# A change to a kernel

A Trainium2 kernel in raw Bass. Each change is traced through the code before it is run; then its result is given, and at the end why.

## The inputs

From the reference program:

~~~python
D_MODEL = 1024
BATCH = 1
SEQ = 256
DEPTH = 2
N_A_LAYERS = DEPTH // 2
N_B_LAYERS = DEPTH - N_A_LAYERS
LRU_WIDTH = D_MODEL * 3 // 2
LRU_BLOCKS = 16
LRU_BLOCK_W = LRU_WIDTH // LRU_BLOCKS
CONV_WIDTH = 4
LRU_C = 8.0
N_Q_HEADS = 16
N_KV_HEADS = 2
GROUP = N_Q_HEADS // N_KV_HEADS
HEAD_DIM = 64
ATT_WIDTH = N_Q_HEADS * HEAD_DIM
WINDOW = 128
BLOCK = 128
EPS = 1e-6
DEPTH_2 = 1
N_HEADS_MOBA = 8
N_HEADS_SB = 8
D_MOBA = N_HEADS_MOBA * HEAD_DIM
D_SB = N_HEADS_SB * HEAD_DIM
MOBA_BLOCK = 256
MOBA_TOP_K = 3
Q_CHUNK = 128
ROPE_THETA = 500000.0
ROPE_DIM = HEAD_DIM // 4
D_FF = 2816
FFN_RES = 0.5
D_IN = 3 * D_MOBA + 3 * D_SB + 2 * D_MODEL
NEG = -1e30
_drawn_inputs = setup_inputs
def setup_inputs(seed=0):
    out = dict(first_inputs(seed))
    for name, value in second_inputs(seed + 1).items():
        if name != "x":
            out[name + "_2"] = value
    return out
def setup_inputs(seed=0):
    import zlib
    import numpy as np
    out = dict(_drawn_inputs(seed))
    spreads = {}
    factors = {'a_norm_g': 5.197,
     'a_gate_r_b': 8.0,
     'a_gate_i_b': 8.0,
     'kv_norm_g': 8.0,
     'k_norm_g': 8.0,
     'b_norm_g': 8.0,
     'q_norm_g': 8.0,
     'sinks': 41.343,
     'ffn1_norm_2': 21.744,
     'mix_norm_2': 21.824,
     'b_gate_2': 200.0,
     'ffn2_norm_2': 23.864}
    for name, (base, spread) in spreads.items():
        noise = np.random.default_rng([zlib.crc32(name.encode()), seed]).standard_normal(out[name].shape)
        drawn = base * np.exp(spread * noise) if base else spread * noise
        out[name] = __import__('jax').numpy.asarray(drawn.astype(out[name].dtype))
    for name, factor in factors.items():
        out[name] = (out[name] * factor).astype(out[name].dtype)
    return out
~~~

## The kernel

This version passes the check below. Parts that the changes do not touch are left out, as marked.

~~~python
from contextlib import ExitStack
import numpy as np
import concourse.bass as bass
from concourse import mybir
F32 = mybir.dt.float32
F32R = mybir.dt.float32r
# ... lines 7 to 12 stand in the diff
D = 1024
KD = D // P
LRU = 1536
LT = LRU // P
LB = 96
LG = 4
CONV = 4
LRU_C = 8.0
HD = 64
# ... lines 22 to 26 left out
SCALE = HD ** -0.5
FFN_RES = 0.5
SLOPES = [float(np.float32(2.0 ** (-8.0 * (h + 1) / NQ))) for h in range(NQ)]
SC = T + P
BIG = 1e30
TWO_PI = 2.0 * np.pi
ROUND = 1.5 * 2.0 ** 23
TURN_1 = 6.28125
TURN_2 = float(np.float32(np.round((TWO_PI - TURN_1) * 2.0 ** 19) / 2.0 ** 19))
TURN_PARTS = [TURN_1, TURN_2, TWO_PI - TURN_1 - TURN_2]
PI_LOW = float(np.nextafter(np.float32(np.pi), np.float32(0)))
HALF = 4 * T
RING = 4
# ... lines 40 to 43 left out
C_X, C_G, C_AO, C_KV, C_Q, C_BG, C_BO, C_F1, C_D1 = 0, 6, 12, 18, 19, 23, 27, 31, 53
C_MIX, C_BR, C_WO, C_F2, C_D2, C_END = 64, 84, 88, 92, 114, 125
STOP = 9
LIMITS = {1: C_KV, 2: C_F1, 3: C_MIX, 4: C_F2, 5: C_END, 9: C_END}
H_RI = [8, 12, 16, 18]
def half_of(chunk):
    return 2 * chunk + 2 * sum(h <= 2 * chunk + 2 * g for g, h in enumerate(H_RI))
SPLIT_BY_DVE = range(24, 30)
CONV_W, CONV_B, BR, BI, LAM = 0, 48, 60, 72, 84
# ... lines 53 to 63 stand in the diff
LAG = 4
def swa_bank(s):
    return 0 if s == 2 else 4 + s % 2
def mix_bank(c):
    return 7 if c == 2 else 4 + c % 2
def constants():
    c = np.zeros((P, N_CONST), np.float32)
    p = np.arange(P)[:, None]
    j = np.arange(P)[None, :]
    c[:, IDENT:IDENT + P] = p == j
    same = p // HD == j // HD
# ... lines 75 to 82 stand in the diff
    c[:, CMASK:CMASK + T] = np.where(dist >= 0, 0.0, -BIG)
# ... lines 84 to 91 stand in the diff
        freq[0, h * HD:h * HD + 8] = half
        freq[0, h * HD + 8:h * HD + 16] = half
    return c, freq
def build(nc, I, out):
    ctx = ExitStack()
    with ctx:
        def sb(name, shape, dt=F32):
            return ctx.enter_context(nc.sbuf_tensor(name, shape, dt))
        def sem(name):
            return ctx.enter_context(nc.semaphore(name))
        stage = sb("stage", [P, 2, 2, HALF])
        w_hi = sb("w_hi", [P, RING, HALF], F32R)
        w_lo = sb("w_lo", [P, RING, HALF], F32R)
        gate_st = sb("gate_st", [P, 2, 2, GATE_COLS])
        xres = sb("xres", [P, KD, T])
        a_hi = sb("a_hi", [P, 30, T], F32R)
        a_lo = sb("a_lo", [P, 30, T], F32R)
        arena = sb("arena", [P, 62, T])
        rows_n = sb("rows_n", [KD, P])
        rows_a = sb("rows_a", [ROWS_A, P])
        rows_b = sb("rows_b", [ROWS_B, P])
        par_n = sb("par_n", [P, KD])
        par_a = sb("par_a", [P, ROWS_A])
        par_b = sb("par_b", [P, ROWS_B])
        con = sb("con", [P, N_CONST])
        ones = sb("ones", [P, P])
        eps = sb("eps", [P, 1])
        pos = sb("pos", [P, T], I32)
        sink = sb("sink", [P, NQ])
        cosine = sb("cosine", [P, T])
        sine = sb("sine", [P, T])
        half_pi = sb("half_pi", [P, 1])
        q_gain = sb("q_gain", [P, 1])
        lam = sb("lam", [P, 8, LT])
        n_ms = sb("n_ms", [P, TB])
# ... lines 127 to 134 stand in the diff
        esink = sb("esink", [P, 2 * (NQ + NH)])
        rden = sb("rden", [P, 2 * (NQ + NH)])
        bank = [ctx.enter_context(nc.psum_tensor(f"bank{b}", [P, 512], F32)) for b in range(8)]
        def tiles(t, n=1):
            return arena[:, t:t + n, :].rearrange("p t n -> p (t n)")
        flat = arena[:, :, :].rearrange("p t n -> p (t n)")
        SQ, XNF = 24, 32
        XB, GATE, RR, II, AA = 0, 12, 24, 36, 48
        gate_hi = tiles(AA, 14).rearrange("p (g w n) -> p g w n", g=2, w=2)
        x_in, con_in = sem("x_in"), sem("con_in")
        rows_n_in, rows_a_in, rows_b_in = sem("rows_n_in"), sem("rows_a_in"), sem("rows_b_in")
        pos_in, sink_in, id_in = sem("pos_in"), sem("sink_in"), sem("id_in")
        stage_in = [sem(f"stage_in{q}") for q in range(4)]
        gate_in = [sem("gate_in0"), sem("gate_in1")]
        set_done = sem("set_done")
        hi_done, w_done, ring_free = sem("hi_done"), sem("w_done"), sem("ring_free")
        acc_done, x_ready, sq_ready, ms_ready = sem("acc_done"), sem("x_ready"), sem("sq_ready"), sem("ms_ready")
        std_ready, rstd_ready, rb_ready, rb_sb = sem("std_ready"), sem("rstd_ready"), sem("rb_ready"), sem("rb_sb")
        xn_ready, xh_ready, xl_ready = sem("xn_ready"), sem("xh_ready"), sem("xl_ready")
        par_t, par_ready, lam_e, lam_step, lam_ready = (
            sem(n) for n in ("par_t", "par_ready", "lam_e", "lam_step", "lam_ready"))
        conv_b, conv_s, conv_x, xbh, xbl = sem("conv_b"), sem("conv_s"), sem("conv_x"), sem("xbh"), sem("xbl")
        ri_sig = sem("ri_sig")
        lru_a, lru_t, lru_aa, lru_m, lru_s, lru_bx, lru_b, lru_h, lru_silu = (
            sem(n) for n in ("lru_a", "lru_t", "lru_aa", "lru_m", "lru_s", "lru_bx", "lru_b", "lru_h", "lru_silu"))
# ... lines 160 to 170 stand in the diff
        ff_g, ff_u, m_val = sem("ff_g"), sem("ff_u"), sem("m_val")
        silu_b, yb_f, yb_hi, yb_lo = sem("silu_b"), sem("yb_f"), sem("yb_hi"), sem("yb_lo")
        ff_silu, ff_f, ff_hi, ff_lo = sem("ff_silu"), sem("ff_f"), sem("ff_hi"), sem("ff_lo")
        trig_s, trig_r, trig_abs, trig_ready = sem("trig_s"), sem("trig_r"), sem("trig_abs"), sem("trig_ready")
        m_raw, rope_p, rope_a, rope_done = sem("m_raw"), sem("rope_p"), sem("rope_a"), sem("rope_done")
        z_done, z_sb, sb_abs, sb_exp, sb_ln, sp_done, c_done, d_done, w_exp = (
            sem(n) for n in ("z_done", "z_sb", "sb_abs", "sb_exp", "sb_ln", "sp_done", "c_done", "d_done", "w_exp"))
        ym_hi, ym_lo, g_sig = sem("ym_hi"), sem("ym_lo"), sem("g_sig")
        br_done, mg_a, mg_b, mg_f, mg_hi, mg_lo = (
            sem(n) for n in ("br_done", "mg_a", "mg_b", "mg_f", "mg_hi", "mg_lo"))
        fin_t, fin_a, fin_d, out_done = sem("fin_t"), sem("fin_a"), sem("fin_d"), sem("out_done")
        def source(n):
# ... lines 183 to 185 left out
            chunk = next(c for c in range(C_END) if half_of(c) == n - n % 2)
# ... lines 187 to 193 left out
            return flat[:, at:at + SC]
        def dist_bias(n):
            return tiles(53 + n % 6)
        def stick_z(n):
            return flat[:, 48 * T + (n % 6) * SC:48 * T + (n % 6 + 1) * SC]
        def stick_sp(n):
# ... lines 200 to 206 stand in the diff
        @block.sync
        def _(sp):
            sp.dma_start(ident, I["constants"][:, IDENT:IDENT + P]).then_inc(id_in, 16)
            sp.dma_start(rows_n[:, :], I["a_norm_g"].rearrange("o (k p) -> (o k) p", p=P)).then_inc(rows_n_in, 16)
            xt = I["x"].rearrange("o (b p) d -> p (o b) d", p=P)
            sp.dma_start(tiles(0, 8).rearrange("p (b d) -> p b d", b=TB), xt).then_inc(x_in, 16)
            def load(chunk, src, first=None):
                n = src.shape[1] // 2
                for h in range(2):
                    if first is not None:
                        sp.wait_ge(w_done, first + h)
                    sp.dma_start(stage[:, chunk % 2, h, :].rearrange("p (b n) -> p b n", b=n),
                                 src[:, h * n:(h + 1) * n, :]).then_inc(stage_in[2 * (chunk % 2) + h], 16)
# ... lines 220 to 223 left out
            def split(chunk):
                return half_of(chunk) + 1
# ... lines 226 to 248 left out
            if STOP >= 2:
                stream(C_KV, 1, lambda j: col(I["w_kv"], j))
# ... lines 251 to 274 left out
        def _(pool):
            pool.memset(ones[:, :], 1.0).then_inc(set_done, 1)
            pool.memset(eps[:, :], EPS).then_inc(set_done, 1)
            pool.memset(half_pi[:, :], float(np.pi / 2)).then_inc(set_done, 1)
# ... lines 279 to 294 left out
            for h in range(2):
                pool.dma_start(rows_b[K_G:K_G + 1, h * HD:(h + 1) * HD], I["k_norm_g"].rearrange("(o d) -> o d", o=1))\
                    .then_inc(rows_b_in, 16)
                pool.dma_start(rows_b[Q_G:Q_G + 1, h * HD:(h + 1) * HD], I["q_norm_g"]).then_inc(rows_b_in, 16)
            pool.dma_start(rows_b[FREQ:FREQ + 1, :], I["freq"]).then_inc(rows_b_in, 16)
            pool.dma_start(con[:, P:N_CONST], I["constants"][:, P:N_CONST]).then_inc(con_in, 16)
            pool.dma_start(pos[:, :], I["positions_2"].to_broadcast([P, T])).then_inc(pos_in, 16)
            pool.dma_start(sink[:, :], I["sinks"].to_broadcast([P, NQ])).then_inc(sink_in, 16)
# ... lines 303 to 319 left out
            def square_sums(n):
# ... lines 321 to 324 left out
                def plus(a, b, w):
                    pool.tensor_tensor(tiles(SQ + a, w), tiles(SQ + a, w), tiles(SQ + b, w), ALU.add).then_inc(sq_add, 1)
# ... lines 327 to 337 left out
                pool.tensor_tensor(tiles(SQ), tiles(SQ), tiles(SQ + 1), ALU.add).then_inc(sq_sum, 1)
# ... lines 339 to 347 left out
            pool.wait_ge(hn_done, 1)
# ... lines 349 to 366 left out
        def _(pe):
            SPLIT = ((w_hi, a_hi), (w_hi, a_lo), (w_lo, a_hi))
            def passes(dst, slot, c, k, start, stop):
                for n, (w, a) in enumerate(SPLIT):
                    mm = pe.matmul(dst, w[:, slot, c:c + P],
# ... lines 372 to 374 left out
            def by_token(dst, slot, c, n, k, tb, start, stop):
                for i, (w, a) in enumerate(SPLIT):
                    mm = pe.matmul(dst, a[:, k, tb * P:(tb + 1) * P], w[:, slot, c:c + n],
                                   start=start and i == 0, stop=stop and i == 2, skip_group_check=True)
                return mm
            def col_half(chunk, h, b, first_tile=0, normed=None, ready=None, token=False):
                half = half_of(chunk) + h
                pe.wait_ge(w_done, half + 1 if ready is None else ready)
                for kk in range(4):
                    k = 4 * h + kk
                    if normed is not None:
                        pe.wait_ge(xl_ready, KD * normed + k + 1)
                    if token:
                        for tb in range(TB):
                            mm = by_token(bank[b][:, tb * T:(tb + 1) * T], half % RING, kk * T, T,
                                          first_tile + k, tb, k == 0 and tb == 0, k == KD - 1)
                        continue
                    for m in range(2):
                        mm = passes(bank[b][:, m * T:(m + 1) * T], half % RING, kk * T + m * P,
                                    first_tile + k, k == 0 and m == 0, k == KD - 1)
                mm.then_inc(ring_free, 1)
# ... lines 396 to 398 left out
            def row_half(chunk, h, k, acc=(0, 1, 2, 3), first=False, last=None, ready=None, later=None):
                half = half_of(chunk) + h
                pe.wait_ge(w_done, half + 1 if ready is None else ready)
                for m in range(KD):
                    if later is not None and m == KD // 2:
                        pe.wait_ge(*later)
                    mm = passes(bank[acc[m // 2]][:, (m % 2) * T:(m % 2 + 1) * T], half % RING, m * P, k,
                                first and m % 2 == 0, last is not None)
                    if last is not None and m in (1, 3, 5):
                        mm.then_inc(last, 1)
                mm.then_inc(ring_free, 1)
            def mean_squares(n, b):
                pe.wait_ge(sq_sum, n)
                for tb in range(TB):
                    mm = pe.matmul(bank[b][:, tb:tb + 1], tiles(SQ)[:, tb * P:(tb + 1) * P], ones[:, 0:1],
                                   start=True, stop=True)
                mm.then_inc(ms_ready, 1)
            def roots(n, b):
                pe.wait_ge(rstd_ready, n + 1)
                for tb in range(TB):
                    mm = pe.matmul(bank[b][:, tb * P:(tb + 1) * P], n_rstd[:, tb:tb + 1].to_broadcast([P, P]),
                                   ident, start=True, stop=True)
                mm.then_inc(rb_ready, 1)
            pe.wait_ge(id_in, 16)
            pe.wait_ge(rows_n_in, 16)
            pe.transpose(bank[5][:, 0:KD], rows_n[:, :], con[0:KD, IDENT:IDENT + KD]).then_inc(par_t, 1)
            pe.wait_ge(x_in, 16)
            xtok = tiles(0, 8).rearrange("p (b d) -> p b d", b=TB)
            for m in range(KD):
                for tb in range(TB):
                    c = (m % 2) * T + tb * P
                    mm = pe.transpose(bank[m // 2][:, c:c + P], xtok[:, tb, m * P:(m + 1) * P], ident)
                if m % 2:
                    mm.then_inc(acc_done, 1)
            roots(0, 6)
            def gates(g):
                banks = ((0, 1, 2), (3, 6, 7))[g % 2]
                for w in range(2):
# ... lines 437 to 445 left out
                    for k, m, c in GATE_TILES:
                        q = 3 * w + m
                        done[m] += 1
                        mm = passes(bank[banks[q // 2]][:, (q % 2) * T:(q % 2 + 1) * T], half % RING, c, 8 + 3 * g + k,
                                    done[m] == 1 and q % 2 == 0, done[m] == (2, 3, 2)[m])
                    mm.then_inc(ring_free, 1)
            for c in range(6):
# ... lines 453 to 456 left out
                col_chunk(C_X + c, 4 + c % 2, normed=0)
                if c == 0:
                    pe.wait_ge(rows_a_in, 16 * 5)
                    pe.transpose(bank[3][:, 0:ROWS_A], rows_a[:, :], con[0:ROWS_A, IDENT:IDENT + ROWS_A])\
# ... lines 461 to 466 left out
            for c in range(6):
# ... lines 468 to 472 left out
                if c == 2:
                    pe.wait_ge(ri_sig, 2 * LG)
                    pe.wait_ge(rows_b_in, 16 * 12)
                    pe.transpose(bank[6][:, 0:ROWS_B], rows_b[:, :], con[0:ROWS_B, IDENT:IDENT + ROWS_B])\
                        .then_inc(par_t, 1)
            for c in range(6):
                for h in range(2):
                    pe.wait_ge(y_lo, (2 * c + h) // 3 + 1)
                    row_half(C_AO + c, h, 8 + 2 * c + h, first=c == 0 and h == 0,
# ... lines 482 to 533 stand in the diff
                if n >= 2:
                    pe.wait_ge(s_max, 2 * (n - 1))
                r = slice(hrow * HD, (hrow + 1) * HD)
                s = bank[n % 2]
                pe.matmul(s[:, 0:P], q[r, t * T:t * T + P], k[r, 0:P], start=True, stop=True)
                pe.matmul(s[:, P:SC], q[r, t * T + P:(t + 1) * T], k[r, 0:T], start=True, stop=True)\
                    .then_inc(s_done, 1)
            def turn(n):
# ... lines 542 to 545 left out
                for c in range(3):
                    mm = pe.transpose(bank[2 + n % 2][:, c * P:(c + 1) * P], p[:, c * P:(c + 1) * P], ident)
                mm.then_inc(t_done, 1)
            def values(n, o, v, w):
                r = (n % 2) * HD
                dst = bank[o][r:r + HD, (n // 2 % 2) * T:(n // 2 % 2 + 1) * T]
                pe.matmul(dst, v[0], w[:, 0:T], start=True, stop=False, skip_group_check=True)
                pe.matmul(dst[:, P:T], v[1], w[:, T:SC], start=False, stop=True, skip_group_check=True)\
                    .then_inc(o_done, 1)
            def gated_out(c, h):
                if c == 0 and h == 0:
                    pe.wait_ge(s_max, 2 * NQ)
                if h == 0:
# ... lines 559 to 567 stand in the diff
                if LAG <= r < NQ + LAG:
                    turn(r - LAG)
                if r >= LAG + 2:
                    n = r - LAG - 2
                    pe.wait_ge(t_out, n + 1)
                    if n == 0:
                        pe.wait_ge(hn_done, 5)
                    if n % 4 == 0 and n >= 8:
                        pe.wait_ge(o_out, n // 4 - 1)
                    kv = n // 8 * HD
                    values(n, 6 + (n // 4) % 2, [vt[:, tb * P + kv:tb * P + kv + HD] for tb in range(TB)], prob_t(n))
# ... lines 579 to 587 stand in the diff
                gated_out(*divmod(j, 2))
            if STOP < 3:
                return
            def ffn(n, c_pair, c_down, normed):
                first = n * (FT // 2)
                def pair(j, i=0, normed=None):
                    if j >= 2:
                        pe.wait_ge(ff_u, first + j - 1 + i * 2)
                    for u in range(2):
                        for h in range(2):
                            half = half_of(c_pair) + 4 * j + 2 * u + h
                            col_half(c_pair + u, h, 6 - 2 * (j % 2) + u, normed=normed if u == 0 else None,
# ... lines 600 to 604 left out
                pair(0, normed=normed)
# ... lines 606 to 614 left out
                base = half_of(c_down)
# ... lines 616 to 622 left out
                row_half(c_down + 10, 1, 8 + 21, last=acc_done)
            ffn(0, C_F1, C_D1, normed=3)
# ... lines 625 to 627 left out
            def mix_half(j):
# ... lines 629 to 636 left out
                col_half(C_MIX + c, h, mix_bank(c), normed=4 if c == 0 else None, token=c in VALUES)
            for j in range(12):
# ... lines 639 to 643 left out
                if j in ROPE_AT:
# ... lines 645 to 648 left out
                    pe.matmul(bank[6][:, :], con[:, PERM:PERM + P], tiles(48 + 2 * (n % 2), 2), start=True, stop=True)\
# ... lines 650 to 704 left out
            for c in range(2):
                for h in range(2):
                    row_half(C_BR + 2 + c, h, 12 + 2 * c + h, acc=(4, 5, 6, 7), first=c == 0 and h == 0,
                             last=br_done if c and h else None)
            pe.wait_ge(mg_a, 4)
            for c in range(4):
                pe.wait_ge(mg_lo, c + 1)
                for h in range(2):
                    row_half(C_WO + c, h, 16 + 2 * c + h, first=c == 0 and h == 0,
                             last=acc_done if c == 3 and h == 1 else None)
# ... lines 715 to 719 left out
            for k in range(KD):
                pe.wait_ge(xn_ready, KD + k + 1)
                for tb in range(TB):
                    c = (k % 4) * P
                    mm = pe.transpose(bank[4 + (k // 4) * 2 + tb][:, c:c + P], tiles(XNF + k)[:, tb * P:(tb + 1) * P],
                                      ident)
                    if k % 4 == 3:
                        mm.then_inc(fin_t, 1)
                if k % 2:
                    pe.wait_ge(sq_ready, 16 + k // 2 + 1)
                    for i in (k - 1, k):
                        for tb in range(TB):
                            mm = pe.matmul(bank[0][:, tb:tb + 1], tiles(SQ + i)[:, tb * P:(tb + 1) * P], ones[:, 0:1],
                                           start=i == 0 and tb == 0, stop=i == KD - 1, skip_group_check=True)
            mm.then_inc(ms_ready, 1)
        @block.scalar
        def _(act):
            def f(out_, in_, func, **kw):
                return nc.scalar.activation(out_, in_, func, **kw)
            def hi(n, i=0, step=0):
                if n >= half_of(LIMITS[STOP]) or n in SPLIT_BY_DVE:
                    return
                src, landed, count = source(n)
                act.wait_ge(landed, count + i * (16 * step // 4))
                if n >= RING:
                    act.wait_ge(ring_free, n - RING + 1 + i * step)
                f(w_hi[:, n % RING, 0:src.shape[-1]], src, ACT.Copy).then_inc(hi_done, 1)
            def squares(n):
                for b in range(4):
                    act.wait_ge(x_ready, 4 * n + b + 1)
                    f(tiles(SQ + 2 * b, 2), wide(xres[:, 2 * b:2 * b + 2, :]), ACT.Square).then_inc(sq_ready, 1)
            def root(n):
                act.wait_ge(ms_ready, TB + n)
                f(n_std[:, :], bank[0 if n == 5 else 2][:, 0:TB], ACT.Sqrt, scale=1.0 / D, bias=eps[:, 0:1])\
                    .then_inc(std_ready, 1)
            def gained_hi(s, dst, k):
                f(a_hi[:, dst + k, :], xres[:, k, :], ACT.Identity, scale=GAINS[s][:, k:k + 1]).then_inc(xh_ready, 1)
# ... lines 757 to 778 left out
            for tb in range(TB):
                f(tiles(SQ + 4 * tb, 4), tiles(4 * tb, 4), ACT.Square, accum_out=n_ms[:, tb:tb + 1]).then_inc(ms_ready, 1)
            act.wait_ge(ms_ready, 2)
            f(n_std[:, :], n_ms[:, :], ACT.Sqrt, scale=1.0 / D, bias=eps[:, 0:1]).then_inc(std_ready, 1)
            hi(0)
            hi(1)
            for k in range(KD):
                act.wait_ge(xn_ready, k + 1)
                f(a_hi[:, k, :], tiles(XNF + k), ACT.Copy).then_inc(xh_ready, 1)
            hi(2)
            hi(3)
            def xb_hi(c):
                act.wait_ge(conv_x, 2 * c + 2)
                f(wide(a_hi[:, 8 + 2 * c:10 + 2 * c, :]), tiles(XB + 2 * c, 2), ACT.Copy).then_inc(xbh, 1)
            x_end = {half_of(c) + 1: c for c in range(6)}
            gate_end = {H_RI[g] + 1: g for g in range(LG)}
            for n in range(half_of(C_G)):
                if n - 1 in x_end:
                    xb_hi(x_end[n - 1])
                if n == 6:
                    f(lam[:, 0, :], par_a[:, LAM:LAM + LT], ACT.Abs).then_inc(lam_e, 1)
                    act.wait_ge(lam_e, 1)
                    f(lam[:, 1, :], lam[:, 0, :], ACT.Exp, scale=-1.0).then_inc(lam_e, 1)
                if n not in x_end:
                    hi(n + 4)
                act.wait_ge(ring_free, n + 1)
                if n in x_end:
# ... lines 806 to 808 left out
                    for m in range(2):
                        t = 2 * c + m
                        f(tiles(XB + t), bank[4 + c % 2][:, m * T:(m + 1) * T], ACT.Identity,
                          scale=par_a[:, CONV_W + 3 * LT + t:CONV_W + 3 * LT + t + 1],
                          bias=par_a[:, CONV_B + t:CONV_B + t + 1]).then_inc(conv_b, 1)
                    hi(n + 4)
                if n in gate_end:
                    g = gate_end[n]
                    for q in range(6):
                        w, t = q // 3, 3 * g + q % 3
                        b = bank[((0, 1, 2), (3, 6, 7))[g % 2][q // 2]]
                        y = f(tiles((RR, II)[w] + t), b[:, (q % 2) * T:(q % 2 + 1) * T], ACT.Sigmoid,
                              bias=par_a[:, (BR, BI)[w] + t:(BR, BI)[w] + t + 1])
                        if q % 3 == 2:
                            y.then_inc(ri_sig, 1)
            def decay(g):
                act.wait_ge(ri_sig, 2 * g + 1)
                for m in range(3):
                    t = 3 * g + m
                    s = f(tiles(AA + t), tiles(RR + t), ACT.Exp, scale=lam[:, 7, t:t + 1])
                s.then_inc(lru_a, 1)
                for m in range(3):
                    t = 3 * g + m
                    s = f(tiles(RR + t), tiles(RR + t), ACT.Tanh, scale=lam[:, 7, t:t + 1])
                s.then_inc(lru_t, 1)
            def lru_root(g):
                act.wait_ge(lru_m, g + 1)
                f(tiles(RR + 3 * g, 3), tiles(RR + 3 * g, 3), ACT.Sqrt, scale=-1.0).then_inc(lru_s, 1)
# ... lines 837 to 839 left out
            act.preload_act_table(ACT.Sqrt)
# ... lines 841 to 845 left out
            def silu(c):
# ... lines 847 to 849 left out
                else:
                    act.wait_ge(ring_free, 22 + 2 * c)
                    f(tiles(GATE + 2 * c, 2), bank[4 + c % 2][:, :], ACT.Silu).then_inc(lru_silu, 1)
            def y_up(g):
                act.wait_ge(y_f, g + 1)
                f(wide(a_hi[:, 8 + 3 * g:11 + 3 * g, :]), tiles(XB + 3 * g, 3), ACT.Copy).then_inc(y_hi, 1)
# ... lines 856 to 867 left out
            y_up(3)
            for n in range(36, 40):
                hi(n)
            for n in range(40, 44):
                hi(n)
# ... lines 873 to 908 stand in the diff
                s = score_buf(n)
                e = f(s[:, 0:P], s[:, 0:P], ACT.Exp, bias=ntop[:, 2 * n:2 * n + 1], accum_out=rsum[:, 2 * n:2 * n + 1])
                e = f(s[:, P:SC], s[:, P:SC], ACT.Exp, bias=ntop[:, 2 * n + 1:2 * n + 2],
                      accum_out=rsum[:, 2 * n + 1:2 * n + 2])
                if sinks is not None:
                    e = f(esink[:, 2 * n:2 * n + 2], ntop[:, 2 * n:2 * n + 2], ACT.Exp, bias=sinks)
                e.then_inc(p_exp, 1)
            def turned(n):
                act.wait_ge(t_done, n + 1)
                if n >= 3:
                    act.wait_ge(o_done, n - 2)
                f(prob_t(n), bank[2 + n % 2][:, 0:SC], ACT.Copy).then_inc(t_out, 1)
            act.wait_ge(sink_in, 16)
            def out_hi(c):
# ... lines 923 to 929 stand in the diff
                    softmax_exp(r, sink[:, r:r + 1])
                if r >= LAG:
                    turned(r - LAG)
                if r in SWA_HI:
                    hi(48 + SWA_HI[r])
# ... lines 935 to 953 left out
            norm(2, half_of(C_F1), [(3, 0)])
            def ffn(n, c_pair, c_down):
                first, base = n * (FT // 2), half_of(c_pair) + 4
                def pair(j, i=0):
# ... lines 958 to 971 left out
                    f(wide(a_hi[:, bass.ds(i * 4 + (8 + 2 * j), 2), :]) if j >= 3 else wide(a_hi[:, 8 + 2 * j:10 + 2 * j, :]),
                      tiles(44 + 2 * (j % 2), 2), ACT.Copy).then_inc(ff_hi, 1)
# ... lines 974 to 978 left out
                if n == 0:
# ... lines 980 to 983 left out
                    f(cosine[:, :], tiles(59), ACT.Sin, scale=-1.0, bias=half_pi[:, 0:1]).then_inc(trig_ready, 1)
                base_d = half_of(c_down) + 4
# ... lines 986 to 993 left out
            norm(3, half_of(C_MIX), [(4, 0)])
            def mix_values(c):
                act.wait_ge(ring_free, half_of(C_MIX) + 2 * c + 2)
                for tb in range(TB):
                    at = (16 if c < 6 else 20) * T + tb * 512 + (c % 2) * T
                    v = f(flat[:, at:at + T], bank[4 + c % 2][:, tb * T:(tb + 1) * T], ACT.Identity,
                          scale=n_rstd[:, tb:tb + 1])
                v.then_inc(m_val, 1)
            def branch_hi(b):
                act.wait_ge(o_done, NQ + 4 * b + 4)
                f(wide(a_hi[:, 8 + 2 * b:10 + 2 * b, :]), bank[6 + b % 2][:, :], ACT.Copy).then_inc(ym_hi, 1)
# ... lines 1005 to 1025 left out
            for r in range(NH + 5):
                if r < NH:
# ... lines 1028 to 1032 left out
                    f(stick_ln(r), stick_ln(r), ACT.Exp, scale=-1.0).then_inc(sb_exp, 1)
                    act.wait_ge(sb_exp, r + 1)
                    f(stick_ln(r), stick_ln(r), ACT.Ln, bias=ones[:, 0:1]).then_inc(sb_ln, 1)
# ... lines 1036 to 1046 left out
            for m in range(2 * KD):
                f(tiles(32 + m), tiles(32 + m), ACT.Sigmoid, bias=par_b[:, B_GATE + m:B_GATE + m + 1]).then_inc(g_sig, 1)
# ... lines 1049 to 1052 left out
            for c in range(4):
                act.wait_ge(mg_f, c + 1)
                f(wide(a_hi[:, 16 + 2 * c:18 + 2 * c, :]), tiles(2 * c, 2), ACT.Copy).then_inc(mg_hi, 1)
# ... lines 1056 to 1069 left out
            act.wait_ge(rstd_ready, 6)
            for q in (0, 2):
                act.wait_ge(fin_t, q + 1)
                f(tiles(8 + 2 * q, 2), bank[4 + q][:, :], ACT.Identity, scale=n_rstd[:, 0:1]).then_inc(fin_a, 1)
        @block.vector
        def _(dve):
            def lo(n, i=0, step=0):
                if n >= half_of(LIMITS[STOP]):
                    return
                src, landed, count = source(n)
                w = src.shape[-1]
                if n in SPLIT_BY_DVE:
                    dve.wait_ge(landed, count)
                    dve.wait_ge(ring_free, n - RING + 1)
                    dve.tensor_copy(w_hi[:, n % RING, 0:w], src).then_inc(hi_dve, 1)
# ... lines 1085 to 1096 left out
            def add(n, b, scale=1.0):
                if n and b == 3:
                    dve.wait_ge(ring_free, half_of(NEXT[n]))
# ... lines 1100 to 1104 left out
                else:
                    dve.scalar_tensor_tensor(x, acc[:, :], scale, x, ALU.mult, ALU.add).then_inc(x_ready, 1)
# ... lines 1107 to 1109 left out
            def root_inv(n):
                dve.wait_ge(std_ready, n + 1)
                dve.reciprocal(n_rstd[:, :], n_std[:, :]).then_inc(rstd_ready, 1)
# ... lines 1113 to 1130 left out
            def roots_out(n):
                dve.wait_ge(rb_ready, n + 1)
                dve.tensor_copy(spread[:, :], bank[3][:, 0:T]).then_inc(rb_sb, 1)
                dve.wait_ge(rb_sb, n)
            def rooted(t, b, scale=1.0):
                y = tiles(t, 2).rearrange("p (t n) -> p t n", t=2)
                x = bank[b][:, :].rearrange("p (t n) -> p t n", t=2)
                by = spread[:, :].unsqueeze(1).to_broadcast([P, 2, T])
                if scale == 1.0:
                    return dve.tensor_tensor(y, x, by, ALU.mult)
                return dve.scalar_tensor_tensor(y, x, scale, by, ALU.mult, ALU.mult)
# ... lines 1142 to 1199 left out
            lam_op(dve.reciprocal(z, den))
# ... lines 1201 to 1203 left out
            for odd in range(13, 1, -2):
                lam_op(dve.scalar_tensor_tensor(ser, ser, 1.0 / odd, z2, ALU.add, ALU.mult))
            lam_op(dve.scalar_tensor_tensor(ser, ser, 1.0, z, ALU.add, ALU.mult))
            lam_op(dve.tensor_scalar(big, par_a[:, LAM:LAM + LT], -1.0, 0.0, ALU.mult, ALU.max))
            lam_op(dve.scalar_tensor_tensor(ser, ser, 2.0, big, ALU.mult, ALU.add))
            dve.tensor_scalar(lam[:, 7, :], ser, -LRU_C, 1.0, ALU.mult, ALU.mult).then_inc(lam_ready, 1)
            def lru_square(g):
# ... lines 1211 to 1213 left out
                dve.scalar_tensor_tensor(r, tiles(XB + 3 * g, 3), 1.0, r, ALU.add, ALU.mult).then_inc(lru_m, 1)
            def lru_scan(g):
                dve.wait_ge(lru_b, g + 1)
                dve.wait_ge(lru_a, g + 1)
                for m in range(3):
                    t = 3 * g + m
                    s = dve.tensor_tensor_scan(tiles(XB + t), tiles(AA + t), tiles(II + t), 0.0, ALU.mult, ALU.add)
                s.then_inc(lru_h, 1)
            def gate_out(c):
                dve.wait_ge(ring_free, 22 + 2 * c)
# ... lines 1224 to 1258 left out
            dve.tensor_copy(par_b[:, :], bank[6][:, 0:ROWS_B]).then_inc(par_ready, 1)
            dve.wait_ge(par_ready, 3)
            dve.tensor_scalar(q_gain[:, :], par_b[:, Q_G:Q_G + 1], SCALE, 1.0, ALU.mult, ALU.mult).then_inc(qg_ready, 1)
# ... lines 1262 to 1267 left out
            for n in range(36, 40):
                lo(n)
            for n in range(40, 44):
                lo(n)
            if STOP < 2:
# ... lines 1273 to 1324 stand in the diff
            def masked_max(n, bias, floor):
                dve.wait_ge(s_done, n + 1)
                if n > LAG:
                    dve.wait_ge(t_done, n - LAG)
                s, ps = score_buf(n), bank[n % 2]
                for q, (c, w) in enumerate(((0, P), (P, T))):
                    dve.tensor_tensor_reduce(s[:, c:c + w], ps[:, c:c + w], bias[:, T - w:T], 1.0, floor, ALU.add, ALU.max,
# ... lines 1332 to 1335 left out
            def inverse_sum(n, sinks):
                dve.wait_ge(p_exp, n + 1)
                c = slice(2 * n, 2 * n + 2)
                total = rsum
                if sinks:
                    dve.tensor_tensor(esink[:, c], esink[:, c], rsum[:, c], ALU.add).then_inc(den_sum, 1)
                    dve.wait_ge(den_sum, n + 1)
                    total = esink
                dve.reciprocal(rden[:, c], total[:, c]).then_inc(den_inv, 1)
# ... lines 1345 to 1368 left out
            swa_out(8)
# ... lines 1370 to 1386 left out
            norm(2, 1.0, half_of(C_F1), [(3, 0)])
# ... lines 1388 to 1402 left out
            def ffn(n, c_pair, c_down):
                first, base = n * (FT // 2), half_of(c_pair) + 4
                def pair(j, i=0):
# ... lines 1406 to 1413 left out
                    dve.wait_ge(ring_free, base + 4 * j - 2 + i * 8)
                    rooted(40 + 2 * (j % 2), 6 - 2 * (j % 2)).then_inc(ff_g, 1)
                    if j:
                        lo(base + 4 * j + 2, i, 8)
                    dve.wait_ge(ring_free, base + 4 * j + i * 8)
                    rooted(36 + 2 * (j % 2), 7 - 2 * (j % 2)).then_inc(ff_u, 1)
# ... lines 1420 to 1449 left out
            def rope(n):
# ... lines 1451 to 1453 left out
                dve.tensor_tensor(one, x, cosine[:, :].unsqueeze(1).to_broadcast([P, 2, T]), ALU.mult).then_inc(rope_a, 1)
                dve.tensor_tensor(two, bank[6][:, :].rearrange("p (t n) -> p t n", t=2),
                                  sine[:, :].unsqueeze(1).to_broadcast([P, 2, T]), ALU.mult).then_inc(rope_a, 1)
                dve.wait_ge(rope_a, 2 * n + 2)
                dve.tensor_tensor(tiles(2 * n, 2), tiles(52, 2), tiles(54, 2), ALU.add).then_inc(rope_done, 1)
# ... lines 1459 to 1462 left out
            def mix_out(c):
                dve.wait_ge(ring_free, H_M + 2 * c + 2)
                t = 48 + 2 * (c % 2) if c < 4 else 2 * c - 4 if c < 10 else 2 * c + 8
                rooted(t, mix_bank(c), SCALE if c in (0, 1, 6, 7) else 1.0).then_inc(m_raw, 1)
# ... lines 1467 to 1522 left out
            for b in range(4):
                if b < 3:
                    dve.wait_ge(br_done, b + 1)
                else:
                    dve.wait_ge(ring_free, H_B + 4)
# ... lines 1528 to 1531 left out
            def other(b):
                if b < 3:
                    dve.wait_ge(br_done, b + 4)
                else:
                    dve.wait_ge(ring_free, H_B + 8)
# ... lines 1537 to 1539 left out
            def merged(b):
                dve.wait_ge(mg_a, b + 1)
                dve.wait_ge(mg_b, b + 1)
                dve.tensor_tensor(tiles(2 * b, 2), tiles(32 + 2 * b, 2), tiles(40 + 2 * b, 2), ALU.add).then_inc(mg_f, 1)
# ... lines 1544 to 1577 left out
            dve.wait_ge(rstd_ready, 6)
# ... lines 1579 to 1587 left out
def kernel(**inputs):
# ... lines 1589 to 1592 left out
    con, freq = constants()
# ... lines 1594 to 1602 left out
~~~

## The check

Each version is built for the chip and then run in the instruction-level simulator with its race detector on. The run must end, and the outputs must be finite and agree with the reference within bounds. A version can fail by a data race, a semaphore race, a deadlock, NaN or inf, wrong values, a read of memory that it has not written, or a refusal by the build. The simulator fills memory that was never written with NaN and refuses most reads of bytes that still belong to an earlier tile. The race detector takes semaphore waits and drains, with what follows from them, as order. Queue order serves between TensorE's matmuls and transposes, except in the row-tile case below; on another engine it does not order a compute instruction's write after an earlier compute instruction's read, whatever the distance. It also counts as data races, when nothing orders them, two engines on one PSUM bank and 32-partition quadrant, reads included; two matmuls from different row tiles of one tiling mode into one bank and quadrant; and two Pool instructions in which different Q7 cores both read or both write the same 16 partitions, the cores being counted from each operand's start partition. A wait on an engine's compute instruction covers its earlier compute instructions. Most reads of SBUF or PSUM bytes last written under another tensor's name are refused, padding included.

## Change 1, to the kernel above

~~~diff
--- before.py
+++ after.py
@@ -7,6 +7,7 @@
 I32 = mybir.dt.int32
 ACT = mybir.ActivationFunctionType
 ALU = mybir.AluOpType
+AX = mybir.AxisListType
 P = 128
 T = 256
 TB = T // P
@@ -53,11 +54,10 @@
 ROWS_A = 96
 KV_G, B_G, F1_G, MIX_G, F2_G, FIN_G, B_GATE, K_G, Q_G, FREQ = 0, 8, 16, 24, 32, 40, 48, 64, 65, 66
 ROWS_B = 67
-IDENT, PERM, TRI, E0, E1, DIST, CMASK, SBMASK, BLK2 = 0, 128, 256, 384, 512, 640, 896, 1152, 1536
-N_CONST = 1538
+IDENT, PERM, TRI, DIST, CMASK, SBMASK, N_CONST = 0, 128, 256, 384, 640, 896, 1280
 ROPE_AT = (5, 6, 8, 9)
-HEAD_SQUARES = {5: 0, 6: 1, 7: 2, 9: 3}
-HEAD_ROOTS = {6: 0, 7: 1, 8: 2, 10: 3}
+HEAD_ROOT = {5: (0, 1), 6: (2,), 8: (3,), 10: (4,)}
+HEAD_TURN = {6: (0, 1), 8: (2,), 10: (3,), 11: (4,)}
 SWA_FILL = {0: 11, 1: 12, 2: 13, 4: 14, 7: 15, 11: 16, 16: 17}
 SWA_HI = {2: 12, 4: 13, 7: 14, 11: 15, 14: 16}
 SWA_LO = {2: 12, 5: 13, 8: 14, 12: 15, 15: 16}
@@ -75,8 +75,6 @@
     c[:, PERM:PERM + P] = same * (1.0 * ((p % HD == j % HD - 8) & (j % HD < 16) & (j % HD >= 8))
                                   - 1.0 * ((p % HD == j % HD + 8) & (j % HD < 8)))
     c[:, TRI:TRI + P] = p >= j
-    c[:, E0:E0 + P] = p == j % HD
-    c[:, E1:E1 + P] = p == HD + j % HD
     k = np.arange(T)[None, :]
     dist = P + p - k
     c[:, DIST:DIST + T] = np.where((dist >= 0) & (dist < P), dist, np.float32(1e33))
@@ -84,8 +82,6 @@
     past = np.where(p < j, 0.0, -BIG)
     c[:, SBMASK:SBMASK + P] = past
     c[:, SBMASK + T:SBMASK + SC] = past
-    c[:, BLK2] = np.arange(P) < HD
-    c[:, BLK2 + 1] = np.arange(P) >= HD
     freq = np.zeros((1, P), np.float32)
     half = np.float32(500000.0) ** (-np.arange(8, dtype=np.float32) * np.float32(2.0) / np.float32(16))
     for h in range(2):
@@ -127,8 +123,9 @@
         n_std = sb("n_std", [P, TB])
         n_rstd = sb("n_rstd", [P, TB])
         spread = sb("spread", [P, T])
-        std = sb("std", [P, 8])
-        rstd = sb("rstd", [P, 8])
+        head_sq = sb("head_sq", [P, 5 * 8])
+        head_std = sb("head_std", [P, 5 * 8])
+        head_inv = sb("head_inv", [P, 5 * 8])
         top = sb("top", [P, 2 * (NQ + NH)])
         ntop = sb("ntop", [P, 2 * (NQ + NH)])
         rsum = sb("rsum", [P, 2 * (NQ + NH)])
@@ -160,11 +157,10 @@
         gate_raw, y_f, y_hi, y_lo = sem("gate_raw"), sem("y_f"), sem("y_hi"), sem("y_lo")
         qg_ready = sem("qg_ready")
         hn_inv, hi_dve = sem("hn_inv"), sem("hi_dve")
-        v_raw, k_tok, k_turned = sem("v_raw"), sem("k_tok"), sem("k_turned")
+        v_raw, tok_raw = sem("v_raw"), sem("tok_raw")
         sq_add, sq_sum = sem("sq_add"), sem("sq_sum")
-        q_raw, hn_sq, hn_ms, hn_std, hn_rstd, hn_rb, hn_done = (
-            sem(n) for n in ("q_raw", "hn_sq", "hn_ms", "hn_std", "hn_rstd", "hn_rb", "hn_done"))
-        kdup_ps, kdup_ready = sem("kdup_ps"), sem("kdup_ready")
+        q_raw, hn_sq, hn_sum, hn_std, hn_tok, hn_turn, hn_done = (
+            sem(n) for n in ("q_raw", "hn_sq", "hn_sum", "hn_std", "hn_tok", "hn_turn", "hn_done"))
         bias_ready, s_done, s_max, s_neg, p_exp, den_sum, den_inv, p_norm, t_done, t_out, o_done, o_out = (
             sem(n) for n in ("bias_ready", "s_done", "s_max", "s_neg", "p_exp", "den_sum", "den_inv", "p_norm",
                              "t_done", "t_out", "o_done", "o_out"))
@@ -200,7 +196,13 @@
             return flat[:, 24 * T + (n % 2) * SC:24 * T + (n % 2 + 1) * SC]
         def stick_ln(n):
             return flat[:, 27 * T + (n % 3) * SC:27 * T + (n % 3 + 1) * SC]
-        heads_rstd = tiles(45, 2)
+        def by_tok(n):
+            return tiles(47) if n == 0 else tiles(36 + 2 * (n % 2), 2)
+        def tok_sq(n):
+            return tiles(49 + 2 * (n % 2), 1 if n == 0 else 2)
+        def head_cols(n):
+            return slice(8 * n, 8 * n + (4 if n == 0 else 8))
+        k_twice = tiles(45, 2)
         ident = con[:, IDENT:IDENT + P]
         GAINS = [par_n[:, :]] + [par_b[:, g:g + KD] for g in (KV_G, B_G, F1_G, MIX_G, F2_G, FIN_G)]
         block = ctx.enter_context(nc.Block())
@@ -482,52 +484,39 @@
                              last=acc_done if c == 5 and h == 1 else None)
             if STOP < 2:
                 return
-            def head_squares(n):
-                pe.wait_ge(hn_sq, n + 1)
-                for c in range(TB if n == 0 else 2 * TB):
-                    sq = tiles(49 + 2 * (n % 2), 2)[:, c * P:(c + 1) * P]
-                    mm = pe.matmul(bank[7][:, 2 * c:2 * c + 2], sq, con[:, BLK2:BLK2 + 2], start=True, stop=True)
-                mm.then_inc(hn_ms, 1)
-            def head_roots(n):
-                pe.wait_ge(hn_rstd, n + 1)
-                if n:
-                    pe.wait_ge(hn_done, n)
-                for c in range(TB if n == 0 else 2 * TB):
-                    mm = pe.matmul(bank[6][:, c * P:(c + 1) * P], heads_rstd[:, c * P:(c + 1) * P], ident,
-                                   start=True, stop=True)
-                mm.then_inc(hn_rb, 1)
+            def head_turn(n):
+                pe.wait_ge(hn_tok, n + 1)
+                if n >= 2:
+                    pe.wait_ge(hn_done, n - 1)
+                src = k_twice if n == 0 else by_tok(n)
+                for m in range(2):
+                    for tb in range(TB):
+                        mm = pe.transpose(bank[6 + n % 2][:, m * T + tb * P:m * T + (tb + 1) * P],
+                                          src[:, tb * T + m * P:tb * T + (m + 1) * P], ident)
+                mm.then_inc(hn_turn, 1)
             def swa_half(j):
                 s, h = divmod(j, 2)
                 if h == 0 and s >= 3:
-                    pe.wait_ge(q_raw, s - 1)
-                    if s == 4:
+                    last = {3: 1, 4: 0}.get(s, s - 2)
+                    if last < 5:
+                        pe.wait_ge(tok_raw, last + 1)
+                    else:
+                        pe.wait_ge(q_raw, last - 4)
+                    if last == 0:
                         pe.wait_ge(v_raw, 2)
                 if s == 0:
                     col_half(C_KV, h, 4, first_tile=8, normed=1, token=True)
                 else:
-                    col_half(C_KV + s, h, swa_bank(s), normed=2 if s == 1 else None)
+                    col_half(C_KV + s, h, swa_bank(s), normed=2 if s == 1 else None, token=s < 5)
             pe.wait_ge(con_in, 16)
             for j in range(11):
                 swa_half(j)
                 if j == 3:
                     mean_squares(1, 2)
-                    pe.wait_ge(k_tok, 1)
-                    for tb in range(TB):
-                        mm = pe.transpose(bank[7][:, tb * P:(tb + 1) * P], tiles(47)[:, tb * P:(tb + 1) * P], ident)
-                    mm.then_inc(k_turned, 1)
                 if j == 4:
                     roots(1, 3)
-                if j in HEAD_ROOTS:
-                    head_roots(HEAD_ROOTS[j])
-                if j in HEAD_SQUARES:
-                    head_squares(HEAD_SQUARES[j])
-                if j == 8:
-                    pe.wait_ge(hn_done, 1)
-                    for i in range(2):
-                        mm = pe.matmul(bank[2][:, i * T:(i + 1) * T], con[:, E0 + i * P:E0 + (i + 1) * P], tiles(40),
-                                       start=True, stop=True)
-                    mm.then_inc(kdup_ps, 1)
-            pe.wait_ge(kdup_ready, 1)
+                for n in HEAD_TURN.get(j, ()):
+                    head_turn(n)
             def scores(n, q, k, hrow, t):
                 if n < NQ:
                     pe.wait_ge(hn_done, 2 + n // 4)
@@ -559,9 +548,9 @@
                     pe.wait_ge(yb_lo, c + 1)
                 row_half(C_BO + c, h, 8 + 2 * c + h, acc=(0, 1, 4, 5), first=c == 0 and h == 0,
                          last=acc_done if c == 3 and h == 1 else None,
-                         later=(q_raw, 9) if c == 0 and h == 0 else None)
+                         later=(q_raw, 4) if c == 0 and h == 0 else None)
             vt = tiles(44)
-            pe.wait_ge(q_raw, 3)
+            pe.wait_ge(tok_raw, 3)
             for r in range(NQ + LAG + 2):
                 if r < NQ:
                     scores(r, tiles(0, 8), tiles(41 + r // 8), r % 2, r // 2)
@@ -579,9 +568,7 @@
                 if r in SWA_FILL:
                     swa_half(SWA_FILL[r])
                 if r == 0:
-                    head_squares(4)
-                if r == 1:
-                    head_roots(4)
+                    head_turn(4)
                 if r > NQ:
                     gated_out(*divmod(r - NQ - 1, 2))
             for j in range(LAG + 1, 8):
@@ -873,36 +860,42 @@
             if STOP < 2:
                 return
             norm(1, half_of(C_KV), [(1, 8), (2, 0)])
-            def head_square(s):
-                act.wait_ge(q_raw, s + 1)
-                if s >= 2:
-                    act.wait_ge(hn_ms, s - 1)
-                t, w = (40, 1) if s == 0 else (2 * s - 2, 2)
-                f(tiles(49 + 2 * (s % 2), w), tiles(t, w), ACT.Square).then_inc(hn_sq, 1)
+            def tok_out(n):
+                act.wait_ge(ring_free, half_of(C_KV) + 2 + 2 * n)
+                if n >= 3:
+                    act.wait_ge(hn_turn, n - 1)
+                w = P if n == 0 else T
+                for tb in range(TB):
+                    y = f(by_tok(n)[:, tb * w:(tb + 1) * w], bank[swa_bank(n)][:, tb * T:tb * T + w], ACT.Identity,
+                          scale=n_rstd[:, tb:tb + 1])
+                y.then_inc(tok_raw, 1)
+                act.wait_ge(tok_raw, n + 1)
+                if n >= 2:
+                    act.wait_ge(hn_sum, n - 1)
+                f(tok_sq(n), by_tok(n), ACT.Square).then_inc(hn_sq, 1)
             def head_root(n):
-                w = 2 * TB * (1 if n == 0 else 2)
-                act.wait_ge(hn_ms, n + 1)
-                f(std[:, 0:w], bank[7][:, 0:w], ACT.Sqrt, scale=1.0 / HD, bias=eps[:, 0:1]).then_inc(hn_std, 1)
+                act.wait_ge(hn_sum, n + 1)
+                f(head_std[:, head_cols(n)], head_sq[:, head_cols(n)], ACT.Sqrt, scale=1.0 / HD, bias=eps[:, 0:1])\
+                    .then_inc(hn_std, 1)
+            def head_out(n):
+                act.wait_ge(hn_turn, n + 1)
+                f(tiles(41, 2) if n == 0 else tiles(2 * n - 2, 2), bank[6 + n % 2][:, :], ACT.Identity,
+                  scale=par_b[:, K_G:K_G + 1] if n == 0 else q_gain[:, 0:1]).then_inc(hn_done, 1)
+            act.wait_ge(qg_ready, 1)
             for j in range(12):
-                if j == 2:
-                    act.wait_ge(ring_free, half_of(C_KV) + 2)
-                    f(tiles(47).rearrange("p (b n) -> p b n", b=TB),
-                      bank[4][:, :].rearrange("p (b n) -> p b n", b=TB)[:, :, 0:P], ACT.Copy).then_inc(k_tok, 1)
                 if j == 3:
                     root(1)
-                if j in HEAD_SQUARES:
-                    head_root(HEAD_SQUARES[j])
-                if j == 11:
-                    head_root(4)
                 if j == 4:
-                    head_square(0)
-                    head_square(1)
+                    act.wait_ge(rstd_ready, 2)
+                    tok_out(0)
+                    tok_out(1)
+                for n in HEAD_ROOT.get(j, ()):
+                    head_root(n)
                 if j in (5, 7, 9):
-                    head_square(j // 2)
+                    tok_out(j // 2)
+                for n in HEAD_TURN.get(j, ()):
+                    head_out(n)
                 hi(48 + j)
-                if j == 8:
-                    act.wait_ge(kdup_ps, 1)
-                    f(tiles(41, 2), bank[2][:, :], ACT.Copy).then_inc(kdup_ready, 1)
             act.preload_act_table(ACT.Exp)
             def softmax_exp(n, sinks=None):
                 act.wait_ge(s_neg, n + 1)
@@ -923,7 +916,7 @@
                 act.wait_ge(yb_f, c + 1)
                 f(wide(a_hi[:, 8 + 2 * c:10 + 2 * c, :]), tiles(16 + 2 * c, 2), ACT.Copy).then_inc(yb_hi, 1)
             def gate_silu(c):
-                act.wait_ge(q_raw, 6 + c)
+                act.wait_ge(q_raw, c + 1)
                 f(tiles(8 + 2 * c, 2), tiles(8 + 2 * c, 2), ACT.Silu).then_inc(silu_b, 1)
             for r in range(NQ + LAG):
                 if r < NQ:
@@ -1273,52 +1266,44 @@
                 residual(1)
                 return
             norm(1, 1.0, half_of(C_KV), [(1, 8), (2, 0)])
-            def head_inv(n):
-                w = 2 * TB * (1 if n == 0 else 2)
+            def head_sum(n):
+                dve.wait_ge(hn_sq, n + 1)
+                dve.tensor_reduce(head_sq[:, head_cols(n)], tok_sq(n).rearrange("p (g n) -> p g n", n=HD), AX.X, ALU.add)\
+                    .then_inc(hn_sum, 1)
+            def head_scaled(n):
                 dve.wait_ge(hn_std, n + 1)
-                dve.reciprocal(rstd[:, 0:w], std[:, 0:w]).then_inc(hn_inv, 1)
+                c = head_cols(n)
+                dve.reciprocal(head_inv[:, c], head_std[:, c]).then_inc(hn_inv, 1)
                 dve.wait_ge(hn_inv, n + 1)
-                dve.tensor_copy(heads_rstd[:, 0:w * HD].rearrange("p (h n) -> p h n", n=HD),
-                                rstd[:, 0:w].unsqueeze(2).to_broadcast([P, w, HD])).then_inc(hn_rstd, 1)
-            def head_scaled(n):
-                dve.wait_ge(hn_rb, n + 1)
-                dve.wait_ge(q_raw, n + 1)
+                x = by_tok(n).rearrange("p (g n) -> p g n", n=HD)
+                by = head_inv[:, c].unsqueeze(2).to_broadcast([P, c.stop - c.start, HD])
                 if n == 0:
-                    t, w, g = 40, 1, par_b[:, K_G:K_G + 1]
+                    k2 = k_twice.rearrange("p (g d n) -> p g d n", d=2, n=HD)
+                    dve.tensor_tensor(k2[:, :, 0, :], x, by, ALU.mult)
+                    dve.tensor_tensor(k2[:, :, 1, :], x, by, ALU.mult).then_inc(hn_tok, 1)
                 else:
-                    t, w, g = 2 * n - 2, 2, q_gain[:, 0:1]
-                dve.scalar_tensor_tensor(tiles(t, w), tiles(t, w), g, bank[6][:, 0:w * T], ALU.mult, ALU.mult)\
-                    .then_inc(hn_done, 1)
+                    dve.tensor_tensor(x, x, by, ALU.mult).then_inc(hn_tok, 1)
             def swa_out(s):
                 dve.wait_ge(ring_free, half_of(C_KV) + 2 + 2 * s)
-                if s == 0:
-                    dve.wait_ge(k_turned, 1)
-                    y = dve.tensor_tensor(tiles(40), bank[7][:, 0:T], spread[:, :], ALU.mult)
-                    for tb in range(TB):
-                        dve.tensor_scalar(tiles(44)[:, tb * P:(tb + 1) * P], bank[4][:, tb * T + P:(tb + 1) * T],
-                                          n_rstd[:, tb:tb + 1], 1.0, ALU.mult, ALU.mult).then_inc(v_raw, 1)
-                else:
-                    y = rooted(2 * s - 2, swa_bank(s))
-                y.then_inc(q_raw, 1)
+                rooted(2 * s - 2, swa_bank(s)).then_inc(q_raw, 1)
             dve.wait_ge(qg_ready, 1)
             def swa_slot(j):
                 if j == 3:
                     root_inv(1)
                 if j == 4:
+                    dve.wait_ge(rstd_ready, 2)
+                    for tb in range(TB):
+                        dve.tensor_scalar(tiles(44)[:, tb * P:(tb + 1) * P], bank[4][:, tb * T + P:(tb + 1) * T],
+                                          n_rstd[:, tb:tb + 1], 1.0, ALU.mult, ALU.mult).then_inc(v_raw, 1)
                     roots_out(1)
-                    dve.wait_ge(rstd_ready, 2)
-                    swa_out(0)
-                    swa_out(1)
-                if j % 2 and j >= 5:
+                    head_sum(0)
+                    head_sum(1)
+                for n in HEAD_ROOT.get(j, ()):
+                    head_scaled(n)
+                if j in (5, 7, 9):
+                    head_sum(j // 2)
+                if j % 2 and j >= 11:
                     swa_out(j // 2)
-                if j in HEAD_ROOTS:
-                    head_scaled(HEAD_ROOTS[j])
-                if j == 12:
-                    head_scaled(4)
-                if j in HEAD_SQUARES:
-                    head_inv(HEAD_SQUARES[j])
-                if j == 11:
-                    head_inv(4)
                 lo(48 + j)
             for j in range(12):
                 swa_slot(j)
~~~

### Trace

1. The diff, in order.
- `AX` is added. Constants E0, E1 and BLK2 go, so `con` shrinks to 1280 columns. `HEAD_ROOT` and `HEAD_TURN` replace the old schedules.
- `std` and `rstd` ([P, 8]) become `head_sq`, `head_std` and `head_inv` ([P, 40]).
- Semaphores `k_tok`, `k_turned`, `hn_ms`, `hn_rstd`, `hn_rb`, `kdup_*` go; `tok_raw`, `hn_sum`, `hn_tok`, `hn_turn` come.
- Views: `by_tok` on tiles 47, 38-39 and 36-37, `tok_sq` on 49-52, `k_twice` on 45-46.
- PE: `head_turn` into banks 6/7; `swa_half` is token-major for s < 5 with new bank waits; `later=(q_raw, 4)`; `tok_raw` 3 before scores.
- ACT: `tok_out`, `head_root`, `head_out`; `gate_silu` waits `q_raw` c + 1.
- DVE: `head_sum`, `head_scaled`, and `swa_out` only for s >= 5; the V copies move to slot 4.

2. Space: `con` loses 258 fp32 (1032 bytes) per partition. Two [P, 8] buffers (64 bytes) become three [P, 40] buffers (480 bytes). The sum falls, so no limit is approached.

3. Shapes. For n = 0, `tok_sq(0)` has 256 elements, four groups of 64, and `head_cols(0)` is 0:4. For n >= 1 there are 512 elements, eight groups and eight columns; n = 4 ends at column 40. `k_twice` is (g = 4, d = 2, n = 64) = 512, with column tb*256 + head*128 + d*64. `head_turn` reads `tb*T + m*P`, so m is the KV head, and writes `m*T + tb*P`: tile 41 is head 0 twice and tile 42 head 1 twice, as `tiles(41 + r // 8)` needs. Queries land in tiles 0-7. The values agree.

4. Norm arithmetic: token rows are scaled by `n_rstd[:, tb:tb + 1]`, squared, summed over 64, rooted with 1/HD and eps, inverted, multiplied, turned, then scaled by the K or Q gain. `ring_free` and `rstd_ready` 2 precede the first `tok_out`. This is the same RMS norm in another order. `head_sq`, `head_std` and `head_inv` are each written before being read, through `hn_sum`, `hn_std` and `hn_inv`.

5. Can PE overwrite a bank too early? `half_of(18)` is 36 + 8 = 44. Banks for s = 0..8 are 4, 5, 0, 5, 4, 5, 4, 5, 4. At s = 3 `last` is 1 and the wait is `tok_raw` 2; at s = 4 `last` is 0, with `tok_raw` 1 and `v_raw` 2; s = 5 waits `tok_raw` 4; s = 6 waits `tok_raw` 5; s = 7 and 8 wait `q_raw` 1 and 2. Bank 0 (s = 2) is guarded by `tok_raw` 3 before scores. The `gated_out` wait, `q_raw` 4, covers s = 5..8. All readers of each old bank are covered.

6. Does the pipeline stop? PE at j = 6 runs `head_turn(0)` and `head_turn(1)`, waiting `hn_tok` 1 and 2. DVE slot 5 gives both after `hn_std` 1 and 2 from ACT slot 5, which need `hn_sum` from DVE slot 4, which needs `hn_sq` from ACT slot 4. ACT slot 4 needs `ring_free` 48, PE through j = 3. In the middle, ACT slot 7 needs `ring_free` 52 and `hn_turn` 2, both reachable because half 51 was split in slot 3. At the end, `head_turn(4)` runs at r = 0 after half 55 (split in slot 7); `hn_tok` 5 comes from DVE slot 10, and ACT slot 11 then takes `head_out(4)`. No cycle appears.

7. Reuse of the token tiles: `tok_out(3)` writes tiles 38-39 after `hn_turn` 2, `tok_out(4)` writes 36-37 after `hn_turn` 3. The square tiles wait `hn_sum` n - 1. Turn banks 6/7 wait `hn_done` n - 1, and `values` waits `hn_done` 5. The bodies giving the score and probability addresses are left out, so overlap with tiles 36-39 cannot be decided here.

8. The removed block carried an order. Before, ACT copied K out of bank 4 at j = 2 and raised `k_tok`; PE waited on it, transposed and raised `k_turned`; DVE waited `k_turned` 1 before reading V from bank 4. That chain ordered ACT's read before DVE's. `k_tok` and `k_turned` are both gone.

9. Who reads bank 4 now? ACT slot 4:
`act.wait_ge(rstd_ready, 2)`, then `tok_out(0)`, which waits `ring_free` 46 and reads `bank[swa_bank(n)][:, tb * T:tb * T + w]`: bank 4, columns 0:128 and 256:384, all 128 partitions.
DVE slot 4:
`dve.wait_ge(rstd_ready, 2)`, then two `tensor_scalar` reads of `bank[4][:, tb * T + P:(tb + 1) * T]`: columns 128:256 and 384:512, all 128 partitions. Columns differ, yet bank and quadrants are the same four.

10. Does a semaphore order them? ACT's waits before the read are `rstd_ready` 2, raised by DVE's `root_inv(1)` in slot 3, before the V reads, and `ring_free` 46 from PE. `n >= 3` and `n >= 2` skip the others. ACT never waits `v_raw`; only PE's s = 4 does. DVE's wait is on its own reciprocal, and its slot-3 `lo(51)` follows at most ACT's earlier `hi(51)`. DVE first needs `tok_out(0)` at `head_sum(0)` (`hn_sq` 1), after the V reads. PE's waits on `tok_raw` and `v_raw` join both later but do not separate them.

11. Does it matter that both only read? The Trainium skill's page on PSUM (Partial Sum Buffer) says ScalarE reading against VectorE reading on one bank and 32-partition quadrant raises the collision, disjoint columns included. The check counts it too. Both wait for the same `rstd_ready` 2, which does not order them.

12. The queries' banks (5, 0, 5 and 4 for s = 1..4) have only ACT as reader for those chunks, and the gate banks from s = 5 only DVE; the reuse of bank 4 at s = 4 stands behind PE's `v_raw` 2 wait, so the problem is confined to s = 0. No deadlock or value fault was found. The unordered bank 4 reads exist on every schedule, at ACT `tok_out(0)` against the DVE V copies. The forecast is a PSUM bank race reported there.

Verdict before the run: it fails with a data race (chance of passing: 4 in 100).

### Result

The version failed with a data race.

~~~text
PsumBankConflict: PSUM bank conflict (core 0): DVE READ(bank4) and the earlier Activation READ(bank4) both use PSUM bank 4, partitions 0-31, and nothing orders them: the earlier instruction is Activation instruction #163 and engine DVE is only synchronized with Activation instructions through #161.
Prior Instruction I-6630 : ACT Activation out=[dt.float32@arena_set+12160:[[15872, 128], [1, 128]]] in=[dt.float32@bank4_set+256:[[512, 128], [1, 128]], 0, dt.float32@n_rstd_set+1:[[2, 128], [1, 1]], 0] func=ActivationFunctionType.Identity  update:S[tok_raw]++1
Current Instruction I-8015 : DVE TensorScalarPtr wait:S[rstd_ready]>=2 out=[dt.float32@arena_set+11264:[[15872, 128], [1, 128]]] in=[dt.float32@bank4_set+128:[[512, 128], [1, 128]], dt.float32@n_rstd_set:[[2, 128], [1, 1]], 1] op0=AluOpType.mult reverse0=False op1=AluOpType.mult reverse1=False apply_transpose=False is_tensor_scalar_addr=False is_scalar_tensor_tensor=False is_tensor_tensor_scan=False negate_second_output=False  update:S[v_raw]++1
~~~

## Trying a fix

Steps 8 to 11 found this fault: Activation instruction #163 (I-6630, the `tok_out(0)` read raising `tok_raw`) against I-8015, the V copy waiting only `rstd_ready` 2, with DVE synchronized only through #161. One `tok_raw` 1 wait before both V copies orders them.

~~~diff
--- before.py
+++ after.py
@@ -1293,4 +1293,5 @@
                 if j == 4:
                     dve.wait_ge(rstd_ready, 2)
+                    dve.wait_ge(tok_raw, 1)
                     for tb in range(TB):
                         dve.tensor_scalar(tiles(44)[:, tb * P:(tb + 1) * P], bank[4][:, tb * T + P:(tb + 1) * T],
~~~

The increment sits on the second `tok_out(0)` read and covers the first. ACT reaches it with `ring_free` 46 and `rstd_ready` 2, both independent of DVE slot 4, so no cycle forms. Later `tok_raw` increments follow ACT's own wait for the first, so the count is safe. No space is added. The remaining risk is a second fault hidden by the first, chiefly tiles 36-39 against score or probability buffers whose addresses are left out. Chance of passing: 80 in 100.

The patched version passed the check.

The run confirms that the bank 4 conflict is gone and that no second fault shows in the simulator; the patched version was not run on a chip. The patch cures the fault and leaves the token-major design whole. It gives up some freedom: `roots_out(1)`, later in DVE's queue, now also stands behind ACT's `tok_out(0)`. ACT could instead wait `v_raw` 2 before `tok_out(0)`; no run tested that.

## Why change 1 failed

The deciding rule stands in the check: two engines on one PSUM bank and 32-partition quadrant, reads included, count as a data race when nothing orders them; of the chip, the Trainium skill's page "PSUM — Partial Sum Buffer" says that a ScalarE read overlapping a VectorE read on one bank and quadrant raises `PSUM_COLLISION`, disjoint columns included, and mostly returns wrong data. Before the change, `k_tok`, the PE transpose and `k_turned` ordered the pair. On a chip the result can be wrong whenever the two reads overlap in time; this was not run on one.

The trace in hindsight. The cause was reached as reported. Steps 8 to 10 decided it, and they hold.

One detail of step 1 is false: the V copies did not move to slot 4. They already ran in DVE slot 4, inside `swa_out(0)`, and the change takes them out of it, without its `ring_free` and `k_turned` waits, and puts them ahead of `roots_out(1)`. The forecast does not rest on it.

Step 10's remark on `lo(51)` rested on the left-out body of `lo`; the message's limit of #161 settles that it did not order the pair. Step 7 left open whether score or probability buffers overlap tiles 36-39. The patched version's pass shows no such fault in the simulator, and the waits of step 6 do not stop it there.

To carry over. When a change leaves two engines accessing one PSUM bank and 32-partition quadrant, reads and disjoint columns included, look for an order from the end of one access to the start of the other, direct or through a third engine. A value that both engines wait for does not by itself order the two accesses.
